# A change to a kernel

A Trainium2 kernel in Tile. Each change is traced through the code before it is run; then its result is given, and at the end why.

## The inputs

From the reference program:

~~~python
D_MODEL = 1024
BATCH = 1
SEQ = 1024
DEPTH = 1
N_META = 16
HEAD_DIM = 64
ATTN_HEADS = (D_MODEL // 2) // HEAD_DIM
KV_HEADS = 2
GQA_GROUP = ATTN_HEADS // KV_HEADS
ATTN_WIDTH = ATTN_HEADS * HEAD_DIM
KV_WIDTH = KV_HEADS * HEAD_DIM
LRU_WIDTH = D_MODEL // 2
LRU_BLOCKS = 8
LRU_BLOCK = LRU_WIDTH // LRU_BLOCKS
LRU_C = 8.0
CONV_WIDTH = 4
WINDOW = 128
BLOCK = 128
PAD = BLOCK - N_META
MIX_WIDTH = ATTN_WIDTH + LRU_WIDTH
IN_WIDTH = ATTN_WIDTH + 2 * KV_WIDTH + 2 * LRU_WIDTH
D_FF = 4 * D_MODEL
EPS = 1e-6
NEG = -1e30
kernel_name = "hymba_griffin_swa_sink_hybrid"
_drawn_inputs = setup_inputs
def setup_inputs(seed: int = 0) -> dict:
    key = jax.random.key(seed)
    ks = jax.random.split(key, 20)
    f32 = jnp.float32
    def nrm(k, shape, scale):
        return jax.random.normal(k, shape, f32) * scale
    u = jax.random.uniform(ks[10], (DEPTH, LRU_WIDTH), f32, 0.9, 0.999)
    a0 = u ** (1.0 / LRU_C)
    lru_lambda = jnp.log(a0) - jnp.log1p(-a0)
    return {
        "x": nrm(ks[0], (BATCH, SEQ, D_MODEL), 1.0),
        "meta_tokens": nrm(ks[1], (N_META, D_MODEL), 1.0),
        "g_pre_mix": 1.0 + nrm(ks[2], (DEPTH, D_MODEL), 0.05),
        "w_in": nrm(ks[3], (DEPTH, D_MODEL, IN_WIDTH), D_MODEL ** -0.5),
        "conv_w": nrm(ks[4], (DEPTH, CONV_WIDTH, LRU_WIDTH), CONV_WIDTH ** -0.5),
        "conv_b": nrm(ks[5], (DEPTH, LRU_WIDTH), 0.01),
        "w_a": nrm(ks[6], (DEPTH, LRU_BLOCKS, LRU_BLOCK, LRU_BLOCK), LRU_BLOCK ** -0.5),
        "b_a": nrm(ks[7], (DEPTH, LRU_WIDTH), 0.01),
        "w_x": nrm(ks[8], (DEPTH, LRU_BLOCKS, LRU_BLOCK, LRU_BLOCK), LRU_BLOCK ** -0.5),
        "b_x": nrm(ks[9], (DEPTH, LRU_WIDTH), 0.01),
        "lru_lambda": lru_lambda,
        "attn_sinks": nrm(ks[11], (DEPTH, ATTN_HEADS), 0.5),
        "w_out": nrm(ks[12], (DEPTH, MIX_WIDTH, D_MODEL), MIX_WIDTH ** -0.5),
        "g_post_mix": 1.0 + nrm(ks[13], (DEPTH, D_MODEL), 0.05),
        "g_pre_ffn": 1.0 + nrm(ks[14], (DEPTH, D_MODEL), 0.05),
        "w_ff1": nrm(ks[15], (DEPTH, D_MODEL, D_FF), D_MODEL ** -0.5),
        "w_ff2": nrm(ks[16], (DEPTH, D_FF, D_MODEL), D_FF ** -0.5),
        "g_post_ffn": 1.0 + nrm(ks[17], (DEPTH, D_MODEL), 0.05),
    }
def setup_inputs(seed=0):
    import zlib
    import numpy as np
    out = dict(_drawn_inputs(seed))
    spreads = {}
    factors = {'b_a': 33.567, 'b_x': 25.66, 'attn_sinks': 8.0}
    for name, (base, spread) in spreads.items():
        noise = np.random.default_rng([zlib.crc32(name.encode()), seed]).standard_normal(out[name].shape)
        drawn = base * np.exp(spread * noise) if base else spread * noise
        out[name] = __import__('jax').numpy.asarray(drawn.astype(out[name].dtype))
    for name, factor in factors.items():
        out[name] = (out[name] * factor).astype(out[name].dtype)
    return out
~~~

## The kernel

This version passes the check below.

~~~python
import math
from contextlib import ExitStack, contextmanager
import concourse.bass as bass
import concourse.tile as tile
from concourse import mybir
from concourse.masks import make_identity
from concourse._compat import with_exitstack
F32 = mybir.dt.float32
F32R = mybir.dt.float32r
AF = mybir.ActivationFunctionType
ALU = mybir.AluOpType
PSUM = bass.MemoryType.PSUM
DRAM = bass.MemoryType.DRAM
P = 128
D = 1024
KC = D // P
T = 1024
NMETA = 16
TT = T + NMETA
HD = 64
NPAIR = 4
NLRU = 4
DFF = 4096
NFF = DFF // P
EPS = 1e-6
NEG = -1e30
FILL_LAG = 1000
Q_COL, K_COL, V_COL, X_COL, Y_COL = 0, 512, 640, 768, 1280
@with_exitstack
def hybrid_layer(
    ctx: ExitStack,
    tc: tile.TileContext,
    x, meta_tokens, g_pre_mix, w_in, conv_w, conv_b, w_a, b_a, w_x, b_x,
    lru_lambda, attn_sinks, w_out, g_post_mix, g_pre_ffn, w_ff1, w_ff2,
    g_post_ffn, out,
):
    nc = tc.nc
    x, out = x[0], out[0]
    w_in, w_out, w_ff1, w_ff2 = w_in[0], w_out[0], w_ff1[0], w_ff2[0]
    const = ctx.enter_context(tc.tile_pool(name="const", bufs=1))
    small = ctx.enter_context(tc.tile_pool(name="small", bufs=4))
    slab = ctx.enter_context(tc.tile_pool(name="slab", bufs=1))
    ps = ctx.enter_context(tc.tile_pool(name="ps", bufs=2, space=PSUM))
    dpool = ctx.enter_context(tc.tile_pool(name="dpool", bufs=1, space=DRAM))
    bufs = {"raw": 2, "ws": 4, "a": 16, "b": 17, "c": 8, "d": 4, "e": 2}
    uid = [0]
    def slot(tag, shape, dt=F32):
        uid[0] += 1
        return slab.tile(shape, dt, tag=tag, name=f"{tag}{uid[0]}", bufs=bufs[tag])
    def pair(tag, shape):
        return slot(tag, shape, F32R), slot(tag, shape, F32R)
    def bank(tag, shape=(P, 512)):
        uid[0] += 1
        return ps.tile(list(shape), F32, tag=tag, name=f"ps_{tag}{uid[0]}")
    def f32(ap):
        return ap.bitcast(F32)
    @contextmanager
    def deferred(n):
        tc.cur_priority += n
        yield
        tc.cur_priority -= n
    last_lut = [None]
    def lut(*args, **kwargs):
        ins = nc.scalar.activation(*args, **kwargs).ins
        if last_lut[0] is not None:
            tc.add_manual_dep(
                ins, last_lut[0],
                mybir.DependencyInfo(
                    mybir.DependencyClass.NoSync, mybir.DependencyReason.DATA
                ),
                reason="lut",
            )
        last_lut[0] = ins.name
    def split(hi, lo, src, eng=None):
        if eng is None:
            nc.scalar.copy(hi, src)
        else:
            eng.tensor_copy(hi, src)
        nc.vector.tensor_tensor(lo, src, f32(hi), op=ALU.subtract)
    def split_scaled(hi, lo, src, scale):
        nc.scalar.activation(hi, src, AF.Copy, scale=scale)
        nc.vector.scalar_tensor_tensor(
            lo, src, scale, f32(hi), op0=ALU.mult, op1=ALU.subtract
        )
    def mm3(dst, lhs, rhs, start, stop):
        (lh, ll), (rh, rl) = lhs, rhs
        nc.tensor.matmul(dst, lh, rh, start=start, stop=False, skip_group_check=True)
        nc.tensor.matmul(dst, lh, rl, start=False, stop=False, skip_group_check=True)
        nc.tensor.matmul(dst, ll, rh, start=False, stop=stop, skip_group_check=True)
    ident = const.tile([P, P], F32, name="ident")
    make_identity(nc, ident)
    meta_t = slot("d", [NMETA, D])
    nc.sync.dma_start(meta_t, meta_tokens)
    xt = []
    def load_x(i):
        t_ = slot("c", [P, D])
        nc.sync.dma_start(t_, x[i * P : (i + 1) * P, :])
        xt.append(t_)
    load_x(0)
    load_x(1)
    g_r = slot("e", [16, P])
    nc.sync.dma_start(g_r[0:8, :], g_pre_mix.rearrange("o (k p) -> (o k) p", p=P))
    nc.sync.dma_start(g_r[8:16, :], g_pre_ffn.rearrange("o (k p) -> (o k) p", p=P))
    gcol = const.tile([P, 16], F32, name="gcol")
    pg = bank("o")
    nc.tensor.transpose(pg[:, :16], g_r, ident[:16, :16])
    nc.vector.tensor_copy(gcol, pg[:, :16])
    g_mix_col, g_ffn_col = gcol[:, 0:8], gcol[:, 8:16]
    half_pow = const.tile([P, 1], F32, name="half_pow")
    nc.gpsimd.memset(half_pow, -0.5)
    def rstd_of(ssq_parts, n=P):
        ms = small.tile([P, 1], F32, name="ms", tag="ms")
        if len(ssq_parts) == 1:
            nc.gpsimd.tensor_scalar(ms[:n], ssq_parts[0], EPS, None, op0=ALU.add)
        else:
            nc.vector.scalar_tensor_tensor(
                ms[:n], ssq_parts[0], EPS, ssq_parts[1], op0=ALU.add, op1=ALU.add
            )
        rs = small.tile([P, 1], F32, name="rs", tag="rs")
        nc.gpsimd.tensor_tensor(rs[:n], ms[:n], half_pow[:n], op=ALU.pow)
        return rs[:n]
    def load_cols(cols, tag="ws"):
        raw = slot("raw", [P, KC, P])
        o = 0
        for c0, n in cols:
            w, lo = c0
            nc.sync.dma_start(
                raw[:, :, o : o + n],
                w[:, lo : lo + n].rearrange("(k p) c -> p k c", p=P),
            )
            o += n
        hi, lo_ = pair(tag, [P, KC, P])
        split(hi, lo_, raw)
        return hi, lo_
    def w_q(j):
        return load_cols(
            [((w_in, Q_COL + HD * j), HD), ((w_in, Q_COL + HD * (j + 4)), HD)]
        )
    def w_x_chunk(c):
        return load_cols([((w_in, X_COL + P * c), P)])
    def w_y_chunk(c):
        return load_cols([((w_in, Y_COL + P * c), P)])
    u = [pair("a", [P, TT]) for _ in range(KC)]
    RMS_SC = 1.0 / math.sqrt(D)
    def norm_rows(src, n):
        xn = slot("d", [P, D])
        ssq = small.tile([P, 1], F32, name="ssq", tag="ssq")
        nc.scalar.activation(xn[:n], src, AF.Square, scale=RMS_SC, accum_out=ssq[:n])
        rs = rstd_of([ssq[:n]], n)
        nc.vector.tensor_scalar(xn[:n], src, rs, None, op0=ALU.mult)
        return xn
    def project(w, pieces, sink):
        wh, wl = w
        for t0, n in pieces:
            acc = bank("acc")
            for kc in range(KC):
                uh, ul = u[kc]
                mm3(
                    acc[:, :n], (wh[:, kc, :], wl[:, kc, :]),
                    (uh[:, t0 : t0 + n], ul[:, t0 : t0 + n]),
                    kc == 0, kc == KC - 1,
                )
            sink(acc[:, :n], t0, n)
    ALL = [(0, 272), (272, 256), (528, 256), (784, 256)]
    REAL2 = [(16, 512), (528, 512)]
    zero = slot("ws", [P, 384])
    nc.vector.memset(zero, 0.0)
    km = const.tile([P, 3, P], F32R, name="km")
    vm = const.tile([P, 2, P], F32R, name="vm")
    nc.vector.tensor_copy(km.rearrange("p a b -> p (a b)"), zero)
    nc.vector.tensor_copy(vm.rearrange("p a b -> p (a b)"), zero[:, :256])
    flip = [0]
    def normed(b):
        rows = [(meta_t, NMETA)] if b == 0 else []
        rows += [(xt[2 * b], P), (xt[2 * b + 1], P)]
        return [(norm_rows(s[:m], m), m) for s, m in rows]
    def transposed(b, xn):
        t0, n = ALL[b]
        for kc in range(KC):
            flip[0] += 1
            pt = bank(("pt", "o", "s")[flip[0] % 3])
            o = 0
            for s, m in xn:
                nc.tensor.transpose(
                    pt[:, o : o + m], s[:m, kc * P : (kc + 1) * P], ident[:m, :m]
                )
                o += m
            uh, ul = u[kc]
            split_scaled(
                uh[:, t0 : t0 + n], ul[:, t0 : t0 + n], pt[:, :n],
                g_mix_col[:, kc : kc + 1],
            )
    def fetch(cols, tag="raw"):
        raw = slot(tag, [P, KC, P])
        o = 0
        for lo, n in cols:
            nc.sync.dma_start(
                raw[:, :, o : o + n],
                w_in[:, lo : lo + n].rearrange("(k p) c -> p k c", p=P),
            )
            o += n
        return raw
    def split_w(raw, tag="ws"):
        hi, lo_ = pair(tag, [P, KC, P])
        split(hi, lo_, raw)
        return hi, lo_
    xn = normed(0)
    rk = fetch([(K_COL, P)])
    rv = fetch([(V_COL, P)])
    rq = fetch([(Q_COL, HD), (Q_COL + 4 * HD, HD)], "e")
    load_x(2)
    load_x(3)
    rx = fetch([(X_COL, P)], "e")
    for i in range(4, 8):
        load_x(i)
    wk = split_w(rk, "b")
    wv = split_w(rv, "b")
    transposed(0, xn)
    wq = split_w(rq)
    wx = split_w(rx)
    nsink = const.tile([P, 8], F32, name="nsink")
    nc.sync.dma_start(nsink, attn_sinks[0].partition_broadcast(P))
    prm_r = slot("d", [8, 512])
    nc.sync.dma_start(prm_r[0:4, :], conv_w[0])
    for i, src in enumerate((conv_b, b_a, b_x, lru_lambda)):
        nc.sync.dma_start(prm_r[4 + i : 5 + i, :], src)
    khh = [slot("b", [P, T], F32R) for _ in range(2)]
    kl = slot("b", [P, T], F32R)
    vk = [slot("b", [P, 8, P], F32R) for _ in range(2)]
    HALF = (slice(0, HD), slice(HD, P))
    vt = slot("c", [P, TT])
    def put_k(hh, lo, src):
        for h in range(2):
            r, o = HALF[h], HALF[1 - h]
            nc.scalar.copy(hh[h][r], src[r])
            nc.vector.tensor_copy(hh[h][o], src[r])
            nc.vector.tensor_tensor(lo[r], src[r], f32(hh[h][r]), op=ALU.subtract)
    def sink_k(acc, t0, n):
        o = 0
        if t0 == 0:
            m = slice(0, NMETA)
            put_k([km[:, 0, m], km[:, 1, m]], km[:, 2, m], acc[:, m])
            o = NMETA
        c = slice(t0 + o - NMETA, t0 - NMETA + n)
        put_k([khh[0][:, c], khh[1][:, c]], kl[:, c], acc[:, o:])
    def sink_v(acc, t0, n):
        nc.scalar.copy(vt[:, t0 : t0 + n], acc)
    def new_q():
        q = pair("b", [P, T])
        def sink_q(acc, t0, n):
            c = slice(t0 - NMETA, t0 - NMETA + n)
            for h in range(2):
                r, o = HALF[h], HALF[1 - h]
                split_scaled(q[h][r, c], q[h][o, c], acc[r], HD ** -0.5)
        return q, sink_q
    def new_x(tag="d"):
        xr = slot(tag, [P, TT])
        def sink_x(acc, t0, n):
            nc.scalar.copy(xr[:, t0 : t0 + n], acc)
        return xr, sink_x
    q0, sink_q0 = new_q()
    xr0, sink_x0 = new_x("c")
    for b in range(4):
        if b:
            transposed(b, normed(b))
        piece = [ALL[b]]
        project(wk, piece, sink_k)
        project(wv, piece, sink_v)
        project(wq, piece if b else [(16, 256)], sink_q0)
        project(wx, piece, sink_x0)
    prm = const.tile([P, NLRU, 8], F32, name="prm")
    pp = bank("o")
    for c in range(NLRU):
        nc.tensor.transpose(
            pp[:, c * 8 : (c + 1) * 8], prm_r[:, c * P : (c + 1) * P], ident[:8, :8]
        )
    nc.vector.tensor_copy(prm.rearrange("p a b -> p (a b)"), pp[:, :32])
    nc.vector.tensor_scalar(nsink, nsink, -1.0, None, op0=ALU.mult)
    mask = const.tile([P, 256], F32, name="mask")
    nc.gpsimd.memset(mask, 0.0)
    nc.gpsimd.affine_select(
        out=mask[:, 0:P], in_=mask[:, 0:P], pattern=[[1, P]], compare_op=ALU.is_gt,
        fill=NEG, base=0, channel_multiplier=-1,
    )
    nc.gpsimd.affine_select(
        out=mask[:, P:256], in_=mask[:, P:256], pattern=[[-1, P]],
        compare_op=ALU.is_ge, fill=NEG, base=0, channel_multiplier=1,
    )
    mask1 = const.tile([P, 256], F32, name="mask1")
    nc.gpsimd.memset(mask1[:, 0:P], NEG)
    nc.gpsimd.memset(mask1[:, 0:NMETA], 0.0)
    nc.gpsimd.affine_select(
        out=mask1[:, 0:NMETA], in_=mask1[:, 0:NMETA], pattern=[[1, NMETA]],
        compare_op=ALU.is_gt, fill=NEG, base=P - NMETA, channel_multiplier=-1,
    )
    nc.gpsimd.tensor_copy(mask1[:, P:256], mask[:, P:256])
    lam = prm[:, :, 7]
    sm = [const.tile([P, NLRU], F32, name=f"sm{i}") for i in range(5)]
    base_e = const.tile([P, NLRU], F32, name="base_e")
    nc.vector.memset(base_e, math.e)
    nabs, ee, sv, s2, acc4 = sm
    nc.vector.scalar_tensor_tensor(nabs, lam, -1.0, lam, op0=ALU.mult, op1=ALU.min)
    nc.gpsimd.tensor_tensor(ee, base_e, nabs, op=ALU.pow)
    nc.vector.tensor_scalar(sv, ee, 2.0, None, op0=ALU.add)
    nc.vector.reciprocal(sv, sv)
    nc.vector.tensor_tensor(sv, sv, ee, op=ALU.mult)
    nc.vector.tensor_tensor(s2, sv, sv, op=ALU.mult)
    nc.vector.tensor_scalar(acc4, s2, 1.0 / 15, 1.0 / 13, op0=ALU.mult, op1=ALU.add)
    for k in (11, 9, 7, 5, 3, 1):
        nc.vector.tensor_tensor(acc4, acc4, s2, op=ALU.mult)
        nc.vector.tensor_scalar(acc4, acc4, 1.0 / k, None, op0=ALU.add)
    nc.vector.tensor_tensor(acc4, acc4, sv, op=ALU.mult)
    nc.vector.tensor_scalar(sv, lam, -1.0, 0.0, op0=ALU.mult, op1=ALU.max)
    nc.vector.scalar_tensor_tensor(sv, acc4, 2.0, sv, op0=ALU.mult, op1=ALU.add)
    m8sp = const.tile([P, NLRU], F32, name="m8sp")
    m4sp = const.tile([P, NLRU], F32, name="m4sp")
    nc.vector.tensor_scalar(m8sp, sv, -8.0, None, op0=ALU.mult)
    nc.vector.tensor_scalar(m4sp, sv, -4.0, None, op0=ALU.mult)
    def put_v(dst, src):
        for h in range(2):
            hi, lo = dst[h][..., HALF[h]], dst[h][..., HALF[1 - h]]
            split(hi, lo, src[..., HALF[h]])
    pv = bank("o")
    nc.tensor.transpose(pv[:NMETA, :P], vt[:, :NMETA], ident)
    put_v([vm[:NMETA, 0, :], vm[:NMETA, 1, :]], pv[:NMETA, :P])
    for b in range(2):
        pv = bank("pt", (P, 4, P))
        for i in range(4):
            o = NMETA + (4 * b + i) * P
            nc.tensor.transpose(pv[:, i, :], vt[:, o : o + P], ident)
        put_v([vk[0][:, 4 * b : 4 * b + 4, :], vk[1][:, 4 * b : 4 * b + 4, :]], pv)
    at = [[None] * 4 for _ in range(2)]
    def at_pair(cp):
        for half in range(2):
            at[half][cp] = pair("b", [P, 2, 512])
    def scores(j, half, q):
        sn = [slot("c", [P, 4, 257]) for _ in range(2)]
        negm = small.tile([P, 2, 4], F32, name="negm", tag="negm")
        den = small.tile([P, 2, 4], F32, name="den", tag="den")
        rden = small.tile([P, 2, 4], F32, name="rden", tag="rden")
        for h in range(2):
            nc.vector.tensor_copy(
                sn[h][:, :, 256], nsink[:, j + 4 * h : j + 4 * h + 1].to_broadcast([P, 4])
            )
        for bp in range(2):
            for h in range(2):
                r = HALF[h]
                sp_ = bank("s", (P, 2, 256))
                def qk(dst, b, hi, lo):
                    c = slice(b * P, (b + 1) * P)
                    nc.tensor.matmul(
                        dst, q[h][:, c], hi, start=True, stop=False,
                        skip_group_check=True,
                    )
                    nc.tensor.matmul(
                        dst, q[h][r, c], lo[r], start=False, stop=True,
                        skip_group_check=True,
                    )
                for i in range(2):
                    b = 4 * half + 2 * bp + i
                    if b == 0:
                        qk(sp_[:, i, 0:P], b, km[:, h, :], km[:, 2, :])
                        qk(sp_[:, i, P:256], b, khh[h][:, 0:P], kl[:, 0:P])
                    else:
                        c = slice((b - 1) * P, (b + 1) * P)
                        qk(sp_[:, i, :], b, khh[h][:, c], kl[:, c])
                for i in range(2):
                    b = 4 * half + 2 * bp + i
                    k = 2 * bp + i
                    nc.vector.tensor_tensor_reduce(
                        out=sn[h][:, k, 0:256], in0=sp_[:, i, :],
                        in1=mask1 if b == 0 else mask, scale=-1.0,
                        scalar=nsink[:, j + 4 * h : j + 4 * h + 1],
                        op0=ALU.add, op1=ALU.min, accum_out=negm[:, h, k : k + 1],
                    )
                    lut(
                        sn[h][:, k, :], sn[h][:, k, :], AF.Exp, scale=-1.0,
                        bias=negm[:, h, k : k + 1], accum_out=den[:, h, k : k + 1],
                    )
        for h in range(2):
            nc.vector.reciprocal(rden[:, h, :], den[:, h, :])
            for k in range(4):
                nc.vector.tensor_scalar(
                    sn[h][:, k, 0:256], sn[h][:, k, 0:256], rden[:, h, k : k + 1],
                    None, op0=ALU.mult,
                )
        return sn
    def attend(j, half, sn):
        flat = [t_.rearrange("p a b -> p (a b)") for t_ in sn]
        for h in range(2):
            ph, pl = pair("c", [P, 1024])
            for bp in range(2):
                pt = bank("pt")
                for i in range(2):
                    for s in range(2):
                        o = (2 * i + s) * P
                        nc.tensor.transpose(
                            pt[:, o : o + P],
                            sn[h][:, 2 * bp + i, s * P : (s + 1) * P], ident,
                        )
                c = slice(512 * bp, 512 * bp + 512)
                split(ph[:, c], pl[:, c], pt)
            po = bank("o")
            def av(kb, oc, n, pc, first, last):
                v = vm[:, h, :] if kb == 0 else vk[h][:, kb - 1, :]
                for k, p_ in enumerate((ph, pl)):
                    nc.tensor.matmul(
                        po[:, oc : oc + n], v, p_[:, pc : pc + n],
                        start=first and k == 0, stop=last and k == 1,
                        skip_group_check=True,
                    )
            kb0 = 4 * half
            av(kb0, 0, P, 0, True, False)
            for i in range(3):
                av(kb0 + 1 + i, i * P, 256, P + 256 * i, False, False)
            av(kb0 + 4, 3 * P, P, 7 * P, False, True)
            r, o = HALF[h], HALF[1 - h]
            part, whole = flat[h][r, 0:512], flat[0][r, 512:1024]
            nc.scalar.copy(part, po[o, :])
            nc.vector.tensor_tensor(whole, po[r, :], part, op=ALU.add)
        ah, al = at[half][j // 2]
        split(ah[:, j % 2, :], al[:, j % 2, :], flat[0][:, 512:1024])
    xc = [None] * NLRU
    def conv(c, xr, tag="d"):
        y = slot(tag, [P, TT])
        nc.vector.tensor_scalar(
            y, xr, prm[:, c, 3:4], prm[:, c, 4:5], op0=ALU.mult, op1=ALU.add
        )
        for k in (2, 1, 0):
            s = 3 - k
            nc.vector.scalar_tensor_tensor(
                y[:, s:], xr[:, : TT - s], prm[:, c, k : k + 1], y[:, s:],
                op0=ALU.mult, op1=ALU.add,
            )
        xc[c] = y
    ys = [None] * NLRU
    def fill_q(j):
        def run(w):
            q, sink = new_q()
            project(w, REAL2, sink)
            qs[j] = q
        return run
    def fill_x(c):
        def run(w):
            xr, sink = new_x()
            project(w, ALL, sink)
            conv(c, xr, "b" if c == 3 else "d")
        return run
    def fill_y(c):
        def run(w):
            y = slot("b" if c == 1 else "d", [P, T])
            def sink(acc, t0, n):
                nc.vector.tensor_copy(y[:, t0 - NMETA : t0 - NMETA + n], acc)
            project(w, REAL2, sink)
            ys[c] = y
        return run
    qs = [q0] + [None] * 3
    conv(0, xr0)
    fills = []
    for kind, j in (("q", 1), ("x", 1), ("q", 2), ("x", 2), ("x", 3), ("q", 3)):
        if kind == "q":
            fills.append((lambda j=j: w_q(j), fill_q(j)))
        else:
            fills.append((lambda j=j: w_x_chunk(j), fill_x(j)))
    for c in range(NLRU):
        fills.append((lambda c=c: w_y_chunk(c), fill_y(c)))
    loaded = [fills[0][0]()]
    def next_fill():
        i = len(loaded) - 1
        if i + 1 < len(fills):
            loaded.append(fills[i + 1][0]())
        else:
            loaded.append(None)
        fills[i][1](loaded[i])
    prev = None
    for j in range(NPAIR):
        for half in range(2):
            if j % 2 == 0 and half == 0:
                at_pair(j // 2)
            sn = scores(j, half, qs[j])
            if True:
                with deferred(FILL_LAG):
                    next_fill()
            if prev is not None:
                attend(*prev)
            prev = (j, half, sn)
    attend(*prev)
    graw = slot("e", [P, 2, NLRU, P])
    nc.gpsimd.memset(graw, 0.0)
    for i, w in enumerate((w_a, w_x)):
        for s in range(2):
            r = slice(HD * s, HD * s + HD)
            nc.sync.dma_start(
                graw[r, i, :, r], w[0, s::2].rearrange("n c d -> c n d")
            )
    gh = slot("e", [P, 2, NLRU, P], F32R)
    gl = slot("b", [P, 2, NLRU, P], F32R)
    split(gh, gl, graw)
    rg = [None] * NLRU
    def gates(c):
        ch, cl = pair("b", [P, TT])
        split(ch, cl, xc[c])
        rg[c] = []
        for i in range(2):
            t_ = slot("c", [P, TT])
            for t0, n in ((0, 348), (348, 348), (696, 344)):
                flip[0] += 1
                acc = bank(("s", "pt", "o")[flip[0] % 3])
                mm3(
                    acc[:, :n], (gh[:, i, c, :], gl[:, i, c, :]),
                    (ch[:, t0 : t0 + n], cl[:, t0 : t0 + n]), True, True,
                )
                lut(
                    t_[:, t0 : t0 + n], acc[:, :n], AF.Sigmoid,
                    bias=prm[:, c, 5 + i : 6 + i],
                )
            rg[c].append(t_)
        nc.vector.tensor_tensor(t_, t_, xc[c], op=ALU.mult)
    av = [None] * NLRU
    def decay(c):
        r = rg[c][0]
        av[c] = slot("b", [P, TT])
        lut(av[c], r, AF.Exp, scale=m8sp[:, c : c + 1])
        lut(r, r, AF.Tanh, scale=m4sp[:, c : c + 1])
    def recur(c):
        r, gi = rg[c]
        lut(r, r, AF.Sqrt, scale=-1.0)
        nc.vector.scalar_tensor_tensor(r, av[c], 1.0, r, op0=ALU.add, op1=ALU.mult)
        nc.vector.tensor_tensor(gi, gi, r, op=ALU.mult)
        nc.vector.tensor_tensor_scan(r, av[c], gi, 0.0, op0=ALU.mult, op1=ALU.add)
    def rec_out(c, half):
        o = 512 * half
        y, h = ys[c][:, o : o + 512], rg[c][0]
        lut(y, y, AF.Gelu_apprx_tanh)
        nc.vector.tensor_tensor(y, y, h[:, NMETA + o : NMETA + o + 512], op=ALU.mult)
        ah, al = at[half][2 + c // 2]
        split(ah[:, c % 2, :], al[:, c % 2, :], y)
    wo_raw = [None] * KC
    def load_wo(kc, tag):
        raw = slot(tag, [P, D])
        if kc < 4:
            nc.sync.dma_start(raw[0:HD, :], w_out[HD * kc : HD * kc + HD, :])
            o = HD * (kc + 4)
            nc.sync.dma_start(raw[HD:P, :], w_out[o : o + HD, :])
        else:
            nc.sync.dma_start(raw, w_out[P * kc : P * kc + P, :])
        wo_raw[kc] = raw
    wo = [None] * KC
    def split_wo(kc, tag, eng=None):
        wo[kc] = pair(tag, [P, D])
        split(wo[kc][0], wo[kc][1], wo_raw[kc], eng)
    for c in range(NLRU):
        gates(c)
    for _ in range(2):
        next_fill()
    for cs in ((0, 1), (2, 3)):
        for c in cs:
            decay(c)
        for c in cs:
            recur(c)
    load_wo(0, "raw")
    load_wo(1, "raw")
    for kc in range(2, 4):
        load_wo(kc, "d")
    split_wo(0, "ws", nc.vector)
    for kc in range(1, 4):
        split_wo(kc, "a")
    for cp in (2, 3):
        at[0][cp] = pair("b", [P, 2, 512])
    for c in range(NLRU):
        rec_out(c, 0)
    for kc in range(4, KC):
        load_wo(kc, ("raw", "d")[kc % 2])
        split_wo(kc, "a")
    for cp in (2, 3):
        at[1][cp] = pair("b", [P, 2, 512])
    for c in range(NLRU):
        rec_out(c, 1)
    gmix_b = slot("e", [P, D])
    nc.scalar.dma_start(gmix_b, g_post_mix[0].partition_broadcast(P))
    gffn_b = slot("e", [P, D])
    nc.scalar.dma_start(gffn_b, g_post_ffn[0].partition_broadcast(P))
    h_dram = dpool.tile([T, D], F32, name="h_dram")
    u2 = [[], []]
    u2_tags = ("c", "b")
    w1 = [None] * NFF
    def load_w1(f):
        w1[f] = load_cols([((w_ff1, P * f), P)])
    def out_mm(t, po, kcs):
        half, o = t // 4, (t % 4) * P
        s = slice(o, o + P)
        for n in range(2):
            c = slice(512 * n, 512 * n + 512)
            for kc in kcs:
                ah, al = at[half][kc // 2]
                mm3(
                    po[n], (ah[:, kc % 2, s], al[:, kc % 2, s]),
                    (wo[kc][0][:, c], wo[kc][1][:, c]), kc == 0, kc == KC - 1,
                )
    def out_banks(t):
        tag = ("pt", "o", "acc", "s")[t if t < 4 else 2 + t % 2]
        return [bank(tag), bank(tag)]
    def out_norm(t, po):
        xr = slot("d", [P, D])
        nc.sync.dma_start(xr, x[t * P : (t + 1) * P, :])
        h = slot("d", [P, D])
        ssq = [small.tile([P, 1], F32, name=f"sq{n}", tag=f"sq{n}") for n in range(2)]
        for n in range(2):
            c = slice(512 * n, 512 * n + 512)
            nc.scalar.activation(
                h[:, c], po[n], AF.Square, scale=RMS_SC, accum_out=ssq[n]
            )
        rs = rstd_of(ssq)
        for n in range(2):
            c = slice(512 * n, 512 * n + 512)
            nc.vector.scalar_tensor_tensor(
                h[:, c], po[n], rs, gmix_b[:, c], op0=ALU.mult, op1=ALU.mult
            )
        nc.vector.tensor_tensor(h, h, xr, op=ALU.add)
        nc.sync.dma_start(h_dram[t * P : (t + 1) * P, :], h)
        ssq2 = small.tile([P, 1], F32, name="ssq", tag="ssq")
        nc.scalar.activation(xr, h, AF.Square, scale=RMS_SC, accum_out=ssq2)
        rs2 = rstd_of([ssq2])
        nc.vector.tensor_scalar(xr, h, rs2, None, op0=ALU.mult)
        return xr
    def u2_tiles(t, xn):
        half = t // 4
        if not u2[half]:
            u2[half] = [pair(u2_tags[half], [P, 2, 512]) for _ in range(KC // 2)]
        o = (t % 4) * P
        for k4 in range(0, KC, 4):
            flip[0] += 1
            pt = bank(("pt", "o")[flip[0] % 2], (P, 4, P))
            for i in range(4):
                kc = k4 + i
                nc.tensor.transpose(pt[:, i, :], xn[:, kc * P : (kc + 1) * P], ident)
            for i in range(4):
                kc = k4 + i
                hh, ll = u2[half][kc // 2]
                split_scaled(
                    hh[:, kc % 2, o : o + P], ll[:, kc % 2, o : o + P], pt[:, i, :],
                    g_ffn_col[:, kc : kc + 1],
                )
    pos = [out_banks(t) for t in range(4)]
    for t in range(4):
        out_mm(t, pos[t], range(4))
    prev = None
    for t in range(8):
        if t == 6:
            load_w1(0)
        if t < 4:
            out_mm(t, pos[t], range(4, KC))
            xn = out_norm(t, pos[t])
        else:
            po = out_banks(t)
            out_mm(t, po, range(KC))
            xn = out_norm(t, po)
        if prev is not None:
            u2_tiles(t - 1, prev)
        prev = xn
    load_w1(1)
    u2_tiles(7, prev)
    ft = [None] * NFF
    w2 = [None] * NFF
    def ffn1(f, half):
        wh, wl = w1[f]
        if ft[f] is None:
            ft[f] = pair("a", [P, T])
        acc = bank("acc")
        for kc in range(KC):
            hh, ll = u2[half][kc // 2]
            mm3(
                acc, (wh[:, kc, :], wl[:, kc, :]), (hh[:, kc % 2, :], ll[:, kc % 2, :]),
                kc == 0, kc == KC - 1,
            )
        rt = slot("d", [P, 2, 512])
        nc.scalar.activation(rt[:, 0, :], acc, AF.Relu)
        nc.vector.tensor_tensor(rt[:, 1, :], rt[:, 0, :], rt[:, 0, :], op=ALU.mult)
        c = slice(512 * half, 512 * half + 512)
        split(ft[f][0][:, c], ft[f][1][:, c], rt[:, 1, :])
    def load_w2(f):
        raw = slot("raw", [P, D])
        nc.sync.dma_start(raw, w_ff2[P * f : P * f + P, :])
        w2[f] = pair("a", [P, D])
        split(w2[f][0], w2[f][1], raw)
    facc = [None] * 8
    def ffn2(group, t, first):
        if first:
            facc[t] = slot("b", [P, D])
        pf = []
        for n in range(2):
            flip[0] += 1
            acc = bank(("pt", "o", "s")[flip[0] % 3])
            c = slice(512 * n, 512 * n + 512)
            s = slice(t * P, (t + 1) * P)
            for i, f in enumerate(group):
                mm3(
                    acc, (ft[f][0][:, s], ft[f][1][:, s]),
                    (w2[f][0][:, c], w2[f][1][:, c]), i == 0, i == len(group) - 1,
                )
            if first:
                nc.scalar.copy(facc[t][:, c], acc)
            else:
                nc.vector.tensor_tensor(facc[t][:, c], acc, facc[t][:, c], op=ALU.add)
            pf.append(acc)
        return pf
    def finish(t, pf):
        h = slot("d", [P, D])
        nc.sync.dma_start(h, h_dram[t * P : (t + 1) * P, :])
        o = slot("d", [P, D])
        acc = facc[t]
        ssq = [small.tile([P, 1], F32, name=f"sq{n}", tag=f"sq{n}") for n in range(2)]
        cols = [slice(512 * n, 512 * n + 512) for n in range(2)]
        for n, c in enumerate(cols):
            nc.scalar.activation(
                pf[n], acc[:, c], AF.Square, scale=RMS_SC, accum_out=ssq[n]
            )
            nc.vector.tensor_tensor(o[:, c], acc[:, c], gffn_b[:, c], op=ALU.mult)
        rs = rstd_of(ssq)
        for c in cols:
            nc.vector.scalar_tensor_tensor(
                o[:, c], o[:, c], rs, h[:, c], op0=ALU.mult, op1=ALU.add
            )
            nc.sync.dma_start(out[t * P : (t + 1) * P, c], o[:, c])
    groups = [[2 * i, 2 * i + 1] for i in range(14)] + [[28, 29, 30, 31]]
    ffn1(0, 0)
    ffn1(1, 0)
    ffn1(0, 1)
    load_w1(2)
    ffn1(1, 1)
    for gi, g in enumerate(groups):
        for f in g:
            load_w2(f)
        if gi + 1 < len(groups):
            nf = groups[gi + 1][0]
            if nf + 1 < NFF:
                load_w1(nf + 1)
            for half in range(2):
                ffn1(nf, half)
        for t in range(8):
            pf = ffn2(g, t, gi == 0)
            if gi == len(groups) - 1:
                finish(t, pf)
        if gi + 1 < len(groups):
            for f in groups[gi + 1][1:]:
                if f + 1 < NFF:
                    load_w1(f + 1)
                for half in range(2):
                    ffn1(f, half)
_INS = ['x', 'meta_tokens', 'g_pre_mix', 'w_in', 'conv_w', 'conv_b', 'w_a', 'b_a', 'w_x',
        'b_x', 'lru_lambda', 'attn_sinks', 'w_out', 'g_post_mix', 'g_pre_ffn', 'w_ff1',
        'w_ff2', 'g_post_ffn']
_OUTS = [((1, 1024, 1024), 'float32')]
def kernel(**inputs):
    import numpy as _np
    import concourse.bacc as _bacc
    import concourse.tile as _tile
    from concourse import mybir as _mybir
    from concourse.bass_utils import run_bass_kernel_spmd as _run
    nc = _bacc.Bacc(
        "TRN2", target_bir_lowering=False, num_devices=1, dynamic_dma_scratch_size=1024
    )
    arrays, args = {}, []
    for name in _INS:
        a = _np.ascontiguousarray(inputs[name])
        arrays[f"in_{name}_dram"] = a
        args.append(nc.dram_tensor(f"in_{name}_dram", a.shape, _mybir.dt.from_np(a.dtype), kind="ExternalInput").ap())
    for i, (shape, dtype) in enumerate(_OUTS):
        dt = _mybir.dt.from_np(_np.dtype(dtype))
        args.append(nc.dram_tensor(f"out_{i}_dram", shape, dt, kind="ExternalOutput").ap())
    with _tile.TileContext(nc, schedule_with_timeline_sim=True) as tc:
        hybrid_layer(tc, *args)
    r = _run(nc, [arrays], core_ids=[0])
    got = tuple(r.results[0][f"out_{i}_dram"] for i in range(len(_OUTS)))
    return got[0]
~~~

## The check

Each version is built for the chip and then run in the instruction-level simulator with its race detector on. The run must end, and the outputs must be finite and agree with the reference within bounds. A version can fail by a data race, a semaphore race, a deadlock, NaN or inf, wrong values, a read of memory that it has not written, or a refusal by the build. The simulator fills memory that was never written with NaN and refuses most reads of bytes that still belong to an earlier tile. Tile gives a tile its slot at its first write; tiles of one tag take their slots in the order in which the code first writes them, while other ready work may be reordered; a deadlock over slots is found when the kernel is built.

## Change 1, to the kernel above

~~~diff
--- before.py
+++ after.py
@@ -578,14 +578,9 @@
         rec_out(c, 1)
     gmix_b = slot("e", [P, D])
     nc.scalar.dma_start(gmix_b, g_post_mix[0].partition_broadcast(P))
-    gffn_b = slot("e", [P, D])
-    nc.scalar.dma_start(gffn_b, g_post_ffn[0].partition_broadcast(P))
     h_dram = dpool.tile([T, D], F32, name="h_dram")
-    u2 = [[], []]
-    u2_tags = ("c", "b")
-    w1 = [None] * NFF
-    def load_w1(f):
-        w1[f] = load_cols([((w_ff1, P * f), P)])
+    t4_dram = dpool.tile([P, 2, 4, 512], F32, name="t4_dram")
+    u2f = [[None] * 4 for _ in range(2)]
     def out_mm(t, po, kcs):
         half, o = t // 4, (t % 4) * P
         s = slice(o, o + P)
@@ -625,8 +620,8 @@
         return xr
     def u2_tiles(t, xn):
         half = t // 4
-        if not u2[half]:
-            u2[half] = [pair(u2_tags[half], [P, 2, 512]) for _ in range(KC // 2)]
+        if u2f[half][0] is None:
+            u2f[half] = [slot("c", [P, 2, 512]) for _ in range(4)]
         o = (t % 4) * P
         for k4 in range(0, KC, 4):
             flip[0] += 1
@@ -636,18 +631,92 @@
                 nc.tensor.transpose(pt[:, i, :], xn[:, kc * P : (kc + 1) * P], ident)
             for i in range(4):
                 kc = k4 + i
-                hh, ll = u2[half][kc // 2]
-                split_scaled(
-                    hh[:, kc % 2, o : o + P], ll[:, kc % 2, o : o + P], pt[:, i, :],
-                    g_ffn_col[:, kc : kc + 1],
-                )
+                dst = u2f[half][kc // 2][:, kc % 2, o : o + P]
+                g = g_ffn_col[:, kc : kc + 1]
+                if i % 2:
+                    nc.vector.tensor_scalar(dst, pt[:, i, :], g, None, op0=ALU.mult)
+                else:
+                    nc.scalar.activation(dst, pt[:, i, :], AF.Copy, scale=g)
+    w1v = w_ff1.rearrange("(b k p) c -> b p k c", b=2, p=P)
+    def w1_load(dst, b, p, a0, a1):
+        c0 = 256 * p
+        nc.sync.dma_start(dst, w1v[b][:, :, c0 + P * a0 : c0 + P * a1])
+    def combine(dst, x0, x1, op):
+        nc.vector.tensor_tensor(dst, x0, x1, op=op)
+    def operand(tiles):
+        pairs = []
+        for t_ in tiles:
+            hi, lo = pair("b", [P, 2, 512])
+            split(hi, lo, t_)
+            pairs.append((hi, lo))
+        return pairs
+    def product(acc, w, op, first):
+        wh, wl = w
+        for kc in range(4):
+            hh, ll = op[kc // 2]
+            mm3(
+                acc, (wh[:, kc, :], wl[:, kc, :]), (hh[:, kc % 2, :], ll[:, kc % 2, :]),
+                first and kc == 0, kc == 3,
+            )
+    LO, HI = slice(0, P), slice(P, 2 * P)
+    r1_tile = [None]
+    def prep_a(p):
+        r0 = slot("raw", [P, 4, 256])
+        w1_load(r0, 0, p, 0, 2)
+        if p % 2 == 0:
+            r1_tile[0] = slot("d", [P, 2, 4, P])
+        s2 = r1_tile[0][:, p % 2]
+        w1_load(s2, 1, p, 1, 2)
+        a11, a21 = r0[:, :, LO], r0[:, :, HI]
+        combine(s2, a21, s2, ALU.add)
+        combine(s2, s2, a11, ALU.subtract)
+        combine(a21, a11, a21, ALU.subtract)
+        hi, lo = pair("ws", [P, 4, 256])
+        split(hi, lo, r0)
+        hl = slot("e", [P, 2, 4, P], F32R)
+        split(hl[:, 0], hl[:, 1], s2)
+        return (
+            (hi[:, :, LO], lo[:, :, LO]), (hl[:, 0], hl[:, 1]),
+            (hi[:, :, HI], lo[:, :, HI]),
+        )
+    def prep_b(p):
+        r0 = slot("raw", [P, 4, 256])
+        w1_load(r0, 0, p, 0, 2)
+        r1 = slot("e", [P, 4, 256])
+        w1_load(r1, 1, p, 0, 2)
+        combine(r1[:, :, LO], r1[:, :, LO], r0[:, :, LO], ALU.add)
+        combine(r1[:, :, HI], r1[:, :, HI], r0[:, :, HI], ALU.add)
+        combine(r1[:, :, LO], r1[:, :, LO], r1[:, :, HI], ALU.subtract)
+        hi, lo = pair("ws", [P, 4, 256])
+        split(hi, lo, r1)
+        return (hi[:, :, HI], lo[:, :, HI]), (hi[:, :, LO], lo[:, :, LO])
+    def prep_c(p):
+        r1 = slot("raw", [P, 4, 256])
+        w1_load(r1, 1, p, 0, 2)
+        hi, lo = pair("ws", [P, 4, 256])
+        split(hi, lo, r1)
+        return (hi[:, :, LO], lo[:, :, LO]), (hi[:, :, HI], lo[:, :, HI])
+    fb = {k: [None] * 8 for k in ("11", "12", "21", "22")}
+    FTAG = {
+        "11": ["d", "b"] * 3 + ["b"] * 2, "12": ["a"] * 8, "21": ["a"] * 8, "22": ["c"] * 8,
+    }
+    def block(k, p):
+        q = p // 2
+        if fb[k][q] is None:
+            fb[k][q] = slot(FTAG[k][q], [P, 2, 512])
+        return fb[k][q][:, p % 2, :]
+    def activate(k, q):
+        t_ = fb[k][q]
+        nc.scalar.activation(t_, t_, AF.Relu)
+        nc.scalar.activation(t_, t_, AF.Square)
     pos = [out_banks(t) for t in range(4)]
     for t in range(4):
         out_mm(t, pos[t], range(4))
     prev = None
+    wa = {}
     for t in range(8):
         if t == 6:
-            load_w1(0)
+            wa[0] = prep_a(0)
         if t < 4:
             out_mm(t, pos[t], range(4, KC))
             xn = out_norm(t, pos[t])
@@ -658,95 +727,169 @@
         if prev is not None:
             u2_tiles(t - 1, prev)
         prev = xn
-    load_w1(1)
+        if t == 5:
+            b11 = operand(u2f[0][0:2])
+    wa[1] = prep_a(1)
+    ya = {}
+    def p1(p):
+        ya[p] = bank(("acc", "s")[p // 2 % 2])
+        product(ya[p], wa[p][0], b11, True)
+        nc.scalar.copy(block("11", p), ya[p])
     u2_tiles(7, prev)
-    ft = [None] * NFF
-    w2 = [None] * NFF
-    def ffn1(f, half):
-        wh, wl = w1[f]
-        if ft[f] is None:
-            ft[f] = pair("a", [P, T])
-        acc = bank("acc")
-        for kc in range(KC):
-            hh, ll = u2[half][kc // 2]
-            mm3(
-                acc, (wh[:, kc, :], wl[:, kc, :]), (hh[:, kc % 2, :], ll[:, kc % 2, :]),
-                kc == 0, kc == KC - 1,
-            )
-        rt = slot("d", [P, 2, 512])
-        nc.scalar.activation(rt[:, 0, :], acc, AF.Relu)
-        nc.vector.tensor_tensor(rt[:, 1, :], rt[:, 0, :], rt[:, 0, :], op=ALU.mult)
-        c = slice(512 * half, 512 * half + 512)
-        split(ft[f][0][:, c], ft[f][1][:, c], rt[:, 1, :])
-    def load_w2(f):
-        raw = slot("raw", [P, D])
-        nc.sync.dma_start(raw, w_ff2[P * f : P * f + P, :])
-        w2[f] = pair("a", [P, D])
-        split(w2[f][0], w2[f][1], raw)
-    facc = [None] * 8
-    def ffn2(group, t, first):
-        if first:
-            facc[t] = slot("b", [P, D])
-        pf = []
+    p1(0)
+    p1(1)
+    t3 = [slot("a", [P, 2, 512]) for _ in range(2)]
+    t2 = [slot("a", [P, 2, 512]) for _ in range(2)]
+    for i in range(2):
+        combine(t3[i], u2f[1][2 + i], u2f[1][i], ALU.subtract)
+    for i in range(2):
+        combine(t2[i], t3[i], u2f[0][i], ALU.add)
+    ot2 = operand(t2)
+    ot3 = operand(t3)
+    for i in range(2):
+        combine(u2f[1][i], u2f[1][i], u2f[0][i], ALU.subtract)
+        combine(t2[i], u2f[0][2 + i], t2[i], ALU.subtract)
+        hl = pair("a", [P, 2, 512])
+        split(*hl, t2[i])
         for n in range(2):
-            flip[0] += 1
-            acc = bank(("pt", "o", "s")[flip[0] % 3])
-            c = slice(512 * n, 512 * n + 512)
-            s = slice(t * P, (t + 1) * P)
-            for i, f in enumerate(group):
-                mm3(
-                    acc, (ft[f][0][:, s], ft[f][1][:, s]),
-                    (w2[f][0][:, c], w2[f][1][:, c]), i == 0, i == len(group) - 1,
-                )
-            if first:
-                nc.scalar.copy(facc[t][:, c], acc)
-            else:
-                nc.vector.tensor_tensor(facc[t][:, c], acc, facc[t][:, c], op=ALU.add)
-            pf.append(acc)
-        return pf
-    def finish(t, pf):
+            nc.sync.dma_start(t4_dram[:, n, 2 * i : 2 * i + 2, :], f32(hl[n]))
+    for p in range(16):
+        if p + 2 < 16:
+            wa[p + 2] = prep_a(p + 2)
+        product(ya[p], wa[p][1], ot2, False)
+        nc.scalar.copy(block("12", p), ya[p])
+        if p + 2 < 16:
+            p1(p + 2)
+        product(ya[p], wa[p][2], ot3, False)
+        nc.scalar.copy(block("21", p), ya[p])
+    wb = {0: prep_b(0)}
+    ot1 = operand(u2f[1][0:2])
+    ob22 = operand(u2f[1][2:4])
+    yb = {}
+    def p5(p):
+        yb[p] = bank(("pt", "o")[p % 2])
+        product(yb[p], wb[p][0], ot1, True)
+        nc.vector.tensor_tensor(block("22", p), yb[p], block("21", p), op=ALU.add)
+    p5(0)
+    for p in range(16):
+        if p + 1 < 16:
+            wb[p + 1] = prep_b(p + 1)
+            p5(p + 1)
+        if p == 15:
+            wc = {0: prep_c(0)}
+        product(yb[p], wb[p][1], ob22, False)
+        nc.vector.tensor_tensor(block("12", p), yb[p], block("12", p), op=ALU.add)
+        if p % 2:
+            activate("22", p // 2)
+            activate("12", p // 2)
+        if p == 2:
+            ob21 = operand(u2f[0][2:4])
+    ot4 = [pair("b", [P, 2, 512]) for _ in range(2)]
+    for i in range(2):
+        for n in range(2):
+            nc.sync.dma_start(f32(ot4[i][n]), t4_dram[:, n, 2 * i : 2 * i + 2, :])
+    w2v = w_ff2.rearrange("(q s a p) (b c) -> q a b p s c", s=2, a=2, p=P, b=2)
+    ADD, SUB = ALU.add, ALU.subtract
+    PLAN = [
+        (("12", "22", ADD), ((0, 0),), (("1", 0, 1.0), ("1", 1, -1.0))),
+        (("12", "11", SUB), ((0, 0), (0, 1), ADD), (("1", 1, 1.0),)),
+        (("11", "22", ADD), ((0, 0), (1, 1), ADD), (("0", 0, 1.0), ("1", 1, 1.0))),
+        (("11",), ((0, 1), (1, 1), SUB), (("0", 1, 1.0), ("1", 1, 1.0))),
+        (("22",), ((1, 0), (0, 0), SUB), (("0", 0, 1.0), ("1", 0, 1.0))),
+        (("11", "21", ADD), ((1, 1),), (("0", 0, -1.0), ("0", 1, 1.0))),
+        (("21", "22", SUB), ((1, 0), (1, 1), ADD), (("0", 0, 1.0),)),
+    ]
+    def prep_2(i, q):
+        fx, wx, _ = PLAN[i]
+        raws = []
+        for n, (a, b) in enumerate(wx[:2]):
+            r = slot(("raw", "e")[n], [P, 2, 512])
+            nc.sync.dma_start(r, w2v[q, a, b])
+            raws.append(r)
+        if len(wx) == 3:
+            combine(raws[0], raws[0], raws[1], wx[2])
+        wh, wl = pair("ws", [P, 2, 512])
+        split(wh, wl, raws[0])
+        if len(fx) == 3:
+            f = slot("b", [P, 2, 512])
+            combine(f, fb[fx[0]][q], fb[fx[1]][q], fx[2])
+        else:
+            f = fb[fx[0]][q]
+        fh, fl = pair("b", [P, 2, 512])
+        split(fh, fl, f)
+        return fh, fl, wh, wl
+    facc = {}
+    steps = [(i, q) for i in range(7) for q in range(8)]
+    ready = {}
+    yc = {}
+    for p in range(16):
+        if p + 1 < 16:
+            wc[p + 1] = prep_c(p + 1)
+        if p == 15:
+            ready[steps[0]] = prep_2(*steps[0])
+        y2 = bank(("acc", "s")[p % 2])
+        product(y2, wc[p][0], ob21, True)
+        nc.vector.tensor_tensor(block("11", p), y2, block("11", p), op=ALU.add)
+        y4 = bank(("pt", "o")[p % 2])
+        product(y4, wc[p][1], ot4, True)
+        nc.vector.tensor_tensor(block("21", p), y4, block("21", p), op=ALU.add)
+        if p % 2:
+            activate("11", p // 2)
+            activate("21", p // 2)
+    def finish(t, gffn_b):
         h = slot("d", [P, D])
         nc.sync.dma_start(h, h_dram[t * P : (t + 1) * P, :])
-        o = slot("d", [P, D])
-        acc = facc[t]
+        o = slot("a", [P, D])
+        acc = facc[str(t // 4), t % 4]
         ssq = [small.tile([P, 1], F32, name=f"sq{n}", tag=f"sq{n}") for n in range(2)]
         cols = [slice(512 * n, 512 * n + 512) for n in range(2)]
         for n, c in enumerate(cols):
             nc.scalar.activation(
-                pf[n], acc[:, c], AF.Square, scale=RMS_SC, accum_out=ssq[n]
-            )
+                o[:, c], acc[:, c], AF.Square, scale=RMS_SC, accum_out=ssq[n]
+            )
+        rs = rstd_of(ssq)
+        for n, c in enumerate(cols):
             nc.vector.tensor_tensor(o[:, c], acc[:, c], gffn_b[:, c], op=ALU.mult)
-        rs = rstd_of(ssq)
-        for c in cols:
             nc.vector.scalar_tensor_tensor(
                 o[:, c], o[:, c], rs, h[:, c], op0=ALU.mult, op1=ALU.add
             )
             nc.sync.dma_start(out[t * P : (t + 1) * P, c], o[:, c])
-    groups = [[2 * i, 2 * i + 1] for i in range(14)] + [[28, 29, 30, 31]]
-    ffn1(0, 0)
-    ffn1(1, 0)
-    ffn1(0, 1)
-    load_w1(2)
-    ffn1(1, 1)
-    for gi, g in enumerate(groups):
-        for f in g:
-            load_w2(f)
-        if gi + 1 < len(groups):
-            nf = groups[gi + 1][0]
-            if nf + 1 < NFF:
-                load_w1(nf + 1)
-            for half in range(2):
-                ffn1(nf, half)
-        for t in range(8):
-            pf = ffn2(g, t, gi == 0)
-            if gi == len(groups) - 1:
-                finish(t, pf)
-        if gi + 1 < len(groups):
-            for f in groups[gi + 1][1:]:
-                if f + 1 < NFF:
-                    load_w1(f + 1)
-                for half in range(2):
-                    ffn1(f, half)
+    written = set()
+    for n, (i, q) in enumerate(steps):
+        if n + 1 < len(steps):
+            ready[steps[n + 1]] = prep_2(*steps[n + 1])
+        fh, fl, wh, wl = ready.pop((i, q))
+        if q == 0:
+            accs = [bank(("acc", "s", "pt", "o")[j]) for j in range(4)]
+        for s_ in range(2):
+            for j in range(4):
+                c = slice(j * P, (j + 1) * P)
+                mm3(
+                    accs[j], (fh[:, s_, c], fl[:, s_, c]), (wh[:, s_, :], wl[:, s_, :]),
+                    q == 0 and s_ == 0, q == 7 and s_ == 1,
+                )
+        if q < 7:
+            continue
+        for j in range(4):
+            for half, b, sign in PLAN[i][2]:
+                if (half, j) not in facc:
+                    facc[half, j] = slot("b" if half == "1" else "a", [P, D])
+                dst = facc[half, j][:, 512 * b : 512 * b + 512]
+                if (half, j, b) not in written:
+                    written.add((half, j, b))
+                    nc.scalar.activation(dst, accs[j], AF.Copy, scale=sign)
+                elif sign > 0:
+                    nc.vector.tensor_tensor(dst, accs[j], dst, op=ALU.add)
+                else:
+                    nc.vector.tensor_tensor(dst, dst, accs[j], op=ALU.subtract)
+        if i == 4:
+            gffn_b = slot("a", [P, D])
+            nc.scalar.dma_start(gffn_b, g_post_ffn[0].partition_broadcast(P))
+            for j in range(4):
+                finish(4 + j, gffn_b)
+        if i == 6:
+            for j in range(4):
+                finish(j, gffn_b)
 _INS = ['x', 'meta_tokens', 'g_pre_mix', 'w_in', 'conv_w', 'conv_b', 'w_a', 'b_a', 'w_x',
         'b_x', 'lru_lambda', 'attn_sinks', 'w_out', 'g_post_mix', 'g_pre_ffn', 'w_ff1',
         'w_ff2', 'g_post_ffn']
~~~

### Trace

1. The hunks in order.
- Setup: `gffn_b` leaves tag e. `u2`, `w1` and `load_w1` go. `t4_dram` [P,2,4,512] and `u2f` arrive.
- `u2_tiles`: writes fp32 tiles in tag c, odd `i` on VectorE and even `i` on ScalarE.
- Helpers: `operand` (4 slots of b per call); `product` (12 matmuls into one bank); `prep_a` (raw, d, ws, e); `prep_b` (raw, e, ws); `prep_c` (raw, ws); `block` (11 in d/b, 12 and 21 in a, 22 in c).
- Token loop: `prep_a(0)` at t=6, `b11` at t=5.
- First product: three phases over 16 column pairs, banks acc/s, pt/o, then all four tags; `ot4` passes through DRAM.
- Second product: `PLAN`, 7 products by 8 `q`, four banks each, `facc` in b and a, `finish` with `o` and `gffn_b` in a.

2. Shapes. `w1v` splits 1024 rows into b=2, k=4, p=128, so `w1v[b][:, :, c0:c0+256]` is [128,4,256] and matches `r0`. The `s2` view `r1_tile[0][:, p % 2]` is [128,4,128] and its source is columns 128 to 256 of the pair. `w2v` gives q=8 from 4096/(2·2·128), and `w2v[q, a, b]` is [128,2,512]. Its row number 512q+256s+128a+p matches `fb[k][q][:, p % 2, :]` with pair 2q+s.

3. First product algebra, with A the transposed weight and B the activations. `t3`=B22−B12. `t2`=t3+B11. Then `u2f[1][i]`=B12−B11, written after `t3` has read the old value. `t2` next becomes B21−T2. `prep_a` yields A11, S2=A21+A22−A11 and S3=A11−A21. The bank holds P1 (copied to 11), then P1+P6 (to 12), then +P7 (to 21). `prep_b`: HI=A22+A21, LO=A12+A11−HI. Block 22 = P5+U3 and block 12 = U2+P5+P3. `prep_c` adds A12·B21 to 11 and A22·(B21−T2) to 21. These are the four Winograd results, signs included.

4. Does a read between products break accumulation? `product(ya[p], wa[p][1], ot2, False)` has no start flag. The Trainium skill's PSUM page says that the last flag has no effect and that a matmul without the first flag adds where the bit is set. A bank holds only one group, and `product(..., True)` covers all 512 columns and 128 partitions. ScalarE and VectorE touch that bank between TensorE bursts, and Tile orders same-bank accesses between engines.

5. Activation timing. Is block 21 squared before 22 uses it raw? `p5` runs in phase two, while `activate("21", ...)` comes in phase three. `p5(p + 1)` at odd p writes the next q, so `activate("22", p // 2)` sees two finished halves. `prep_2(0,0)`, issued ahead of the last trip, reads only 12 and 22, both activated.

6. Second product, with A11="11", A12="21", A21="12", A22="22". PLAN 0 is M2 (C21+, C22−), 1 is M6 (C22+), 2 is M1 (C11+, C22+), 3 is M3 (C12+, C22+), 4 is M4 (C11+, C21+), 5 is M5 (C11−, C12+), 6 is M7 (C11+). First writes use `scale=sign`, which covers −1 for ("1",1). Half "1" has its last contribution at i=4, before `finish(4 + j, gffn_b)`. Half "0" ends at i=6.

7. Tag b, 17 slots. At t=5: `at[1]` holds 8 and `b11` 4, so 12 once `at[0]` is gone. Phase one: `b11` 4, `ot2` 4, `ot3` 4 and five blocks of 11 (q=1,3,5,6,7) make 17 exactly. Phase two: 5+4+4, then `ob21` 4 at p=2, 17 again; `b11`, `ot2` and `ot3` have finished by p=15 of phase one. Phase three: 5+`ob21` 4+`ot4` 4=13, plus 3 for the early `prep_2`, 16. Second product: 5+6+4=15.

8. Tag a, 16 slots. `wo` holds 14 until `out_mm` of t=7, which needs none of the later tiles. `t3`, `t2` and the two `hl` pairs take 8 temporarily. Blocks 12 and 21 fill 16. `facc["0", j]` first appears at i=2 and takes slots of block 12, last read by `prep_2(1, 7)`. At i=4: 8+4+1 leaves three for `o`.

9. Tag c, 8. `u2f` takes all. Block 22 q=0 needs one, and `ot1` and `ob22` free four while T1 and T2 free `u2f[0][0:2]`. Before `ob21` at p=2 only q=0 and q=1 have been asked for. Tag d, 4: at t=6 there are the previous `xn`, `r1_tile`, `xr` and `h`. Later three blocks and one rotating `r1_tile`; `finish` rotates `h` through the fourth. Tag e: `gmix_b` plus `hl`(0), and `hl`(1) follows `out_norm` of t=7.

10. Tag ws, 4. `wo[0]` 2 plus `wa[0]` 2 at t=6, and `wa[1]` after t=7. At p=0 `prep_a(2)` wants two more while `wa[0]` still awaits its third product, written later. Is that a cycle? The third product needs `ot3`, `ya[0]` and the copy into block 12 (tag a), none of which comes from `prep_a(2)`. `p1(2)` does wait, but it uses bank s and block 11 in b, and nothing in `product(ya[0], wa[0][2], ot3, False)` needs them. Ready work may pass waiting work, so the slot frees. Trip p=7 has the same shape. The last such request is `prep_a(15)` at p=13. Phases two and three look ahead by one and fit four.

11. Banks. `ya` 0,1 in acc, 2,3 in s, 4 in acc reuses `ya[0]` after its third product. `yb` alternates pt and o. `accs` uses one of two per tag, so the next group can begin before evacuation. Eight banks hold throughout.

12. `ot4`: DMA writes `f32(ot4[i][n])` and TensorE reads the tile as F32R. The DMA engine page says that a float32r destination always casts and needs GpSimd; the bitcast makes both sides fp32 on SP, so it is a plain copy. The bytes came from `split(*hl, t2[i])`, hence already rounded. All four [P,2,512] pieces of `t4_dram` are stored before the loads, through a tracked pool tile like `h_dram`. Whether the builder demands a rounding producer for F32R operands is not something the Trainium skill says, so some risk remains.

13. Operands and space. No combine has two PSUM inputs, GpSimd gets none, and PSUM writes are 4-byte. New tiles are at most 4096 bytes per partition, under the 4160 already in a to d and equal to raw, ws and e. Fp32 sums with three-term splits lose only a little precision.

14. Weighing: algebra, slots and banks all close, two tags exactly at their limit. The riskiest access is the DRAM-restored `ot4`: `f32(hl[n])` on the store and `f32(ot4[i][n])` on the load make both DMAs plain copies of already rounded bytes, and step 12's doubt remains. Next is the ws look-ahead of two, closed by the independence of the third product. The forecast is a pass.

Verdict before the run: it passes the check (chance of passing: 80 in 100).

### Result

The version passed the check. It also gave the right result on a Trainium2 chip.

## Why change 1 passed

A near version deadlocked:

~~~text
DeadlockException: Deadlock detected!
Tile d1064_7444 (needed by I-7445, InstDMACopy from kernel.py::838) is waiting for a slot of tag 'd' of pool 'slab' (bufs=4); all of that tag's slots are held by d1062_7427, d471_3715, d506_3912, d534_4132.
Tile b690_5267 (needed by I-5269, InstTensorCopy from kernel.py::76) is waiting for a slot of tag 'b' of pool 'slab' (bufs=17); all of that tag's slots are held by b492_3802, b520_4022, b548_4242, b562_4352, b576_4462, b589_4596, b590_4597, b591_4600, b592_4601, b593_4604, b594_4605, b595_4608, b596_4609, b615_4746, b616_4747, b617_4750, b618_4751.
[cut]
~~~

From that version to this one:

~~~diff
--- before.py
+++ after.py
@@ -580,5 +580,5 @@
     nc.scalar.dma_start(gmix_b, g_post_mix[0].partition_broadcast(P))
     h_dram = dpool.tile([T, D], F32, name="h_dram")
-    t4_dram = dpool.tile([P, 4, 512], F32, name="t4_dram")
+    t4_dram = dpool.tile([P, 2, 4, 512], F32, name="t4_dram")
     u2f = [[None] * 4 for _ in range(2)]
     def out_mm(t, po, kcs):
@@ -750,5 +750,8 @@
         combine(u2f[1][i], u2f[1][i], u2f[0][i], ALU.subtract)
         combine(t2[i], u2f[0][2 + i], t2[i], ALU.subtract)
-        nc.sync.dma_start(t4_dram[:, 2 * i : 2 * i + 2, :], t2[i])
+        hl = pair("a", [P, 2, 512])
+        split(*hl, t2[i])
+        for n in range(2):
+            nc.sync.dma_start(t4_dram[:, n, 2 * i : 2 * i + 2, :], f32(hl[n]))
     for p in range(16):
         if p + 2 < 16:
@@ -782,8 +785,8 @@
         if p == 2:
             ob21 = operand(u2f[0][2:4])
-            t4 = [slot("c", [P, 2, 512]) for _ in range(2)]
-            for i in range(2):
-                nc.sync.dma_start(t4[i], t4_dram[:, 2 * i : 2 * i + 2, :])
-    ot4 = operand(t4)
+    ot4 = [pair("b", [P, 2, 512]) for _ in range(2)]
+    for i in range(2):
+        for n in range(2):
+            nc.sync.dma_start(f32(ot4[i][n]), t4_dram[:, n, 2 * i : 2 * i + 2, :])
     w2v = w_ff2.rearrange("(q s a p) (b c) -> q a b p s c", s=2, a=2, p=P, b=2)
     ADD, SUB = ALU.add, ALU.subtract
~~~

The tight place is tag c at the end of phase two. `block("22", p)` asks for eight c tiles and c has eight slots, so nothing else may live there until the second product has used them.

The near version broke this. At `p == 2` it put two `t4` tiles in c and freed them only in `ot4 = operand(t4)`, written after the loop. That call needs b slots. The message shows b690 waiting with all 17 held; counting `slot` and `bank` calls makes b690 the first tile of `operand(t4)`. The holders are likely five blocks of "11" (b492, b520, b548, b562, b576), `ot1` (b589 to b592), `ob22` (b593 to b596) and `ob21` (b615 to b618). `ot1` and `ob22` are read by products through p = 15, which need blocks 22 of q = 6 and 7. With `t4` in c only six blocks fit, so the cycle closes. The d1064 wait, probably `h` in `finish`, follows from it.

This version splits `t2` before the loop, stores both halves, and loads them by `nc.sync.dma_start(f32(ot4[i][n]), ...)` straight into b. No c slot is held, so phase two drains, `ot1` and `ob22` free eight, and `ot4` takes four. The rule, slots given at first write and bounded per tag, comes from the check and the message.

The trace in hindsight. The forecast was right. Step 7 carried most of it: 13 in b for phase three, with `ot4` after `ot1` and `ob22`. Step 9 stopped at "Before `ob21` at p=2" and never counted the eight blocks 22 that fill c by p = 15, the place where the near version failed.

Step 5 is false in "issued ahead of the last trip": `prep_2` is called inside trip p = 15, before its products. Step 14 is false in "two tags exactly at their limit": by the trace's own counts a reaches 16, b 17, c 8, d 4, ws 4 and e 2, each its full number of slots.

The result settles step 12's doubt only for this kernel's `ot4`, reloaded from the pool tile `t4_dram`, and step 10's look-ahead of two. Step 10 rested on ready work passing waiting work, which the check states.

To carry over. When a value is reloaded for a later phase of a loop kernel, count its tag at the phase's last trip, and check that whatever frees the reloaded tile does not itself wait for slots that only that phase's end releases.
